# A change to a kernel

A Trainium2 kernel in Tile. Each change is traced through the code before it is run; then its result is given, and at the end why.

## The inputs

From the reference program:

~~~python
D_MODEL = 1024
BATCH = 1
SEQ = 256
DEPTH = 1
HEAD_DIM = 64
N_HEADS_FOX = 8
N_HEADS_MOBA = 8
FOX_WIDTH = N_HEADS_FOX * HEAD_DIM
MOBA_WIDTH = N_HEADS_MOBA * HEAD_DIM
MIX_WIDTH = FOX_WIDTH + MOBA_WIDTH
IN_WIDTH = 3 * FOX_WIDTH + 3 * MOBA_WIDTH + N_HEADS_FOX
Q_BLOCK = 128
MOBA_BLOCK = 256
MOBA_TOPK = 3
MOBA_Q_CHUNK = 64
NUM_BUCKETS = 32
MAX_DISTANCE = 128
N_EXPERTS = 32
TOP_K = 4
D_EXPERT = D_MODEL
SWIGLU_LIMIT = 7.0
SWIGLU_ALPHA = 1.702
EXPERT_ROW_BLOCK = 128
RMS_EPS = 1e-6
D_FF = 2816
F_GROUPS = 4
F_GROUP_CH = 128
F_WIDTH = F_GROUPS * F_GROUP_CH
DA_HEADS = 4
DA_HEAD_DIM = 64
DA_V_DIM = 2 * DA_HEAD_DIM
QK_WIDTH = DA_HEADS * 2 * DA_HEAD_DIM
V_WIDTH = DA_HEADS * DA_V_DIM
GATE_WIDTH = 2 * D_MODEL
IN_WIDTH_2 = F_WIDTH + 2 * QK_WIDTH + V_WIDTH + GATE_WIDTH
REL_BUCKETS = 32
REL_MAX_DIST = 128
NORM_EPS = 1e-6
SUBLN_EPS = 1e-5
_drawn_inputs = setup_inputs
def setup_inputs(seed=0):
    out = dict(first_inputs(seed))
    for name, value in second_inputs(seed + 1).items():
        if name != "x":
            out[name + "_2"] = value
    return out
def setup_inputs(seed=0):
    import zlib
    import numpy as np
    out = dict(_drawn_inputs(seed))
    spreads = {}
    factors = {'g_post_ffn': 3.39,
     'b_router': 2.841,
     'b_gate_up': 8.0,
     'b_down': 8.0,
     'ffn1_norm_2': 6.884,
     'mix_norm_2': 4.402,
     'lambda_q2_2': 37.52,
     'lambda_k2_2': 200.0,
     'subln_g_2': 179.325,
     'ffn2_norm_2': 29.562,
     'final_norm_2': 22.516,
     'rel_bias_2': 7.101,
     'lambda_k1_2': 4.118}
    for name, (base, spread) in spreads.items():
        noise = np.random.default_rng([zlib.crc32(name.encode()), seed]).standard_normal(out[name].shape)
        drawn = base * np.exp(spread * noise) if base else spread * noise
        out[name] = jnp.asarray(drawn.astype(out[name].dtype))
    for name, factor in factors.items():
        out[name] = (out[name] * factor).astype(out[name].dtype)
    return out
~~~

## The kernel

This version passes the check below. Parts that the changes do not touch are left out, as marked.

~~~python
import numpy as np
from contextlib import ExitStack
import concourse.bass as bass
import concourse.tile as tile
from concourse import mybir
import concourse._compat as _compat
def _quiet(msg, *args, **kwargs):
    pass
_compat.warn_once_per_call_stack = _quiet
_compat.log.warn_once_per_call_stack = _quiet
try:
    bass.log.warn_once_per_call_stack = _quiet
# ... lines 13 to 24 left out
T, D, KD = 256, 1024, 8
# ... lines 26 to 32 left out
for _name, _w in (("c", 8), ("b_ada", 48), ("g_pre_mix", 8), ("g_post_mix", 8), ("g_pre_ffn", 8),
                  ("g_post_ffn", 8), ("ffn1_norm_2", 8), ("mix_norm_2", 8), ("ffn2_norm_2", 8),
# ... lines 35 to 78 left out
def build(tc, A, out, dbg=None):
# ... lines 80 to 107 left out
    def add(key, src, cols=4096, parts=128):
# ... lines 109 to 142 left out
    tiles = {}
# ... lines 144 to 147 left out
    def fill():
        while state["issued"] < len(plan):
# ... lines 150 to 160 left out
            _, r, n = min(free)
# ... lines 162 to 183 left out
    def split(pool, src, shape, tag, bufs, pattern=None):
        hi = pool.tile(shape, F32R, name=tag + "h", bufs=bufs)
        lo = pool.tile(shape, F32R, name=tag + "l", bufs=bufs)
        nc.scalar.activation(hi, src, AF.Copy)
        nc.vector.tensor_tensor(lo, src, hi.bitcast(F32), op=OP.subtract)
        return hi, lo
    class Stream:
# ... lines 191 to 193 left out
        def _make(self, n, eng=None):
            while self.made < min(n, len(self.pieces)):
# ... lines 196 to 199 left out
                hi = self.pool.tile([128, 512], F32R, name="wh", bufs=self.bufs)
                lo = self.pool.tile([128, 512], F32R, name="wl", bufs=self.bufs)
                dh = hi
                dl = lo
                if len(src.shape) == 3:
                    dh = hi[:, :].rearrange("p (k n) -> p k n", k=src.shape[1])
                    dl = lo[:, :].rearrange("p (k n) -> p k n", k=src.shape[1])
# ... lines 207 to 210 left out
                self.t[self.made] = (hi, lo)
# ... lines 212 to 216 left out
        def ahead(self, n=None, eng=None):
            self._make(self.used + (self.bufs - 1 if n is None else n), eng)
# ... lines 219 to 247 left out
    pa = fa.enter_context(tc.tile_pool(name="pa", bufs=1, side="right"))
    fs = ExitStack()
    ps = fs.enter_context(tc.tile_pool(name="psa", bufs=2, space=PSUM))
    fp = ExitStack()
    pw = fp.enter_context(tc.tile_pool(name="pw", bufs=1, side="right"))
# ... lines 253 to 286 left out
    nc.vector.tensor_scalar(sg, sg, 1.0, None, op0=OP.add)
    nc.vector.reciprocal(sg, sg)
    nc.vector.tensor_mul(sg, V("c"), sg)
    nc.vector.tensor_copy(cs32[:, :, 5], sg)
    csb = pa.tile([128, 1024], F32, name="csb")
    for c in range(2):
        p = ps.tile([128, 512], F32, name="mm")
        for i in range(4):
            nc.tensor.matmul(p[:, 128 * i:128 * i + 128], lhsT=sg[:, 4 * c + i:4 * c + i + 1].to_broadcast([128, 128]),
                             rhs=ident, start=True, stop=True, skip_group_check=True)
        nc.vector.tensor_copy(csb[:, 512 * c:512 * c + 512], p)
    mod = keep.tile([128, 48], F32, name="mod")
    b_ada = V("b_ada")
    def ada_cols(j, i, col):
        w = chunk(("ada", j))[:, 2048 + 1024 * i:3072 + 1024 * i]
        nc.vector.tensor_tensor_reduce(out=w, in0=w, in1=csb, scale=1.0, scalar=0.0, op0=OP.mult, op1=OP.add,
                                       accum_out=mod[:, col:col + 1])
        if i == 1:
            release(("ada", j))
    ada_row = {}
    def ada_rows(j, r, tag="sc"):
        w = chunk(("ada", j))
        p = ps.tile([128, 256], F32, name=tag, bufs=2)
        for i in range(2):
            for g in range(4):
                k = 4 * i + g
                nc.tensor.matmul(p[32 * g:32 * g + 32], lhsT=cs32[:, k, 5 - r:37 - r], rhs=w[:, 256 * k:256 * k + 256],
                                 start=(i == 0), stop=(i == 1), skip_group_check=True)
        if r == 0:
            ada_row[0] = pa.tile([128, 256], F32, name="row", bufs=1)
            nc.scalar.activation(ada_row[0], p, AF.Copy)
        else:
            nc.vector.tensor_add(ada_row[0], ada_row[0], p)
    def ada_sum(n, dst, b, row=None, tag="sc", bufs=2):
        row = ada_row.pop(0) if row is None else row
        pm = ps.tile([128, 2, 8], F32, name=tag, bufs=bufs)
        for i in range(2):
            nc.tensor.matmul(pm[:, i, 0:n], lhsT=row[:, 128 * i:128 * i + 128], rhs=sel4[:, 0:n], start=True,
# ... lines 325 to 331 stand in the diff
    for k in range(KD):
        sumsq_tile(pa, pss, xT[:, k], k)
# ... lines 334 to 340 stand in the diff
    pieces = [w[k] for q in range(4) for w in (w0, w1) for k in (2 * q, 2 * q + 1)]
    pieces += [(None, lambda c, h=h: wf[:, 4 * h:4 * h + 4], False) for h in range(2)]
    pieces += krows(("win", 2), KD)
    pieces += krows(("win", 5), KD) + cols(("win", 3)) + cols(("win", 4))
    for k in range(KD):
        pieces += [(("wout", k // 4), lambda w, j=1024 * (k % 4) + 512 * c: w[:, j:j + 512], k % 4 == 3 and c == 1)
                   for c in range(2)]
    ws = Stream(pw, pieces, 4)
    first = [ps.tile([128, 2, T], F32, name="vv", bufs=2) for _ in range(2)]
    first += [ps.tile([128, 2, T], F32, name="mm") for _ in range(2)]
    def first_products(n, k):
        wh, wl = ws.get()
        for j in range(4):
            s = slice(128 * j, 128 * j + 128)
            mm3(first[2 * n + j // 2][:, j % 2], wh[:, s], wl[:, s], hh[:, k], hl[:, k], k == 0 and j % 2 == 0,
                k == KD - 1)
    gm = keep.tile([128, KD], F32, name="gm")
    hh = pw.tile([128, KD, T], F32R, name="big_h")
    hl = pw.tile([128, KD, T], F32R, name="big_l")
    def shift(q):
        ada_sum(1, *(t[:, 2 * q:2 * q + 2][:, :, None] for t in (mod, b_ada)))
    def normed(k):
        nc.vector.tensor_mul(xr[:, k], xT[:, k], rs)
    def scale(k):
        if k:
            ada_cols(k // 2, k % 2, 8 + k)
        s_ = mod[:, 8 + k:9 + k]
        nc.vector.tensor_add(s_, s_, b_ada[:, 8 + k:9 + k])
# ... lines 369 to 375 stand in the diff
        (nc.gpsimd if k else nc.vector).tensor_tensor(hl[:, k], ht.pop(k), hh[:, k].bitcast(F32), op=OP.subtract)
    def ahead(n):
        ws.ahead(min(n, 16 - ws.used))
    P = first_products
    seq = [(normed, 0), (normed, 1), (shift, 0), (scale, 0), (high, 0), (low, 0), (ahead, 1), (scale, 1), (high, 1),
           (low, 1), (ahead, 2)]
    seq += [(normed, k) for k in range(2, 6)] + [(ahead, 4), (P, 0, 0), (normed, 6), (normed, 7)]
    for q in range(4):
        k = 2 * q
        if q < 3:
            seq += [(ada_rows, q + 1, 0), (scale, k + 2)]
        if q:
            seq += [(P, 0, k)]
        if q < 3:
            seq += [(shift, q + 1), (high, k + 2), (low, k + 2), (scale, k + 3), (high, k + 3), (low, k + 3)]
        seq += [(P, 0, k + 1), (P, 1, k), (P, 1, k + 1), (ahead, 4)]
    for f, *a in seq:
        f(*a)
    def gain(name, sc0, g):
        a = keep.tile([128, KD], F32, name=name)
        nc.vector.scalar_tensor_tensor(a, mod[:, sc0:sc0 + 8], 1.0, V(g), op0=OP.add, op1=OP.mult)
        return a
    biasM = None
    def moba_table():
        nonlocal biasM
        biasM = keep.tile([128, 8, T], F32, name="bias8")
        pb = ps.tile([8, 384], F32, name="sc", bufs=2)
        nc.tensor.matmul(pb, lhsT=rb, rhs=oh, start=True, stop=True)
        tb = pa.tile([8, 384], F32, name="st", bufs=2)
        nc.vector.tensor_copy(tb, pb)
        tbd = dram.tile([16, 8, 384], F32, name="tbd")
        nc.sync.dma_start(tbd[:, :, :].rearrange("p h c -> h p c"), tb[:, None, :].to_broadcast([8, 16, 384]))
        tap = tbd[:, :, :]
        for i in range(8):
            nc.sync.dma_start(biasM[16 * i:16 * i + 16],
                              bass.AP(tensor=tap.tensor, offset=tap.offset + 127 - 16 * i,
                                      ap=[[3071, 16], [384, 8], [1, T]]))
    def moba_mask(i):
# ... lines 414 to 421 left out
    def proj_tile(st, p, bh, bl, kk=KD):
        for h in range(kk // 4):
# ... lines 424 to 428 left out
            st.ahead()
    def proj_tok(st, p, bh, bl, between=None):
        for k in range(KD):
            if between:
                between(k)
            wh, wl = st.get()
            for tt in range(2):
                s = slice(128 * tt, 128 * tt + 128)
                mm3(p[tt], bh[:, k, s], bl[:, k, s], wh, wl, k == 0, k == KD - 1)
            st.ahead()
        return p
    bg = keep.tile([128, 3072], BF, name="bg")
    def expert_bias(i):
        b = chunk(("bexp",)) if i < 8 else None
        s, r = zip(*((slice(384 * j, 384 * j + 384), rest[:, 384 * (j % 4):384 * (j % 4) + 384])
                     for j in (i, i - 1, i - 3)))
        if i < 8:
            nc.scalar.activation(bg[0:96, s[0]], b[0:96, s[0]], AF.Copy)
            nc.gpsimd.tensor_tensor(r[0][0:64], b[0:64, s[0]], bg[0:64, s[0]], op=OP.subtract)
        if 1 <= i < 9:
            nc.scalar.activation(bg[0:64, s[1]], r[1][0:64], AF.Copy)
            nc.gpsimd.tensor_tensor(r[1][0:32], r[1][0:32], bg[0:32, s[1]], op=OP.subtract)
        if i >= 3:
            nc.vector.tensor_copy(bg[0:32, s[2]], r[2][0:32])
        if i == 7:
            release(("bexp",))
    def q_tile(n, j):
        p = ps.tile([128, T], F32, name="mm")
        proj_tile(ws, p, hh, hl)
        nc.scalar.activation(qT[n][:, j], p, AF.Copy, scale=0.125)
    def k_tile(n, j):
        p = ps.tile([128, T], F32, name="mm")
        proj_tile(ws, p, hh, hl)
        nc.vector.tensor_copy(kT[n][:, j], p)
    proj_out("a")
    for j in range(2):
        nc.vector.tensor_copy(kT["a"][:, 2 * j:2 * j + 2], first[2 + j])
        nc.scalar.activation(qT["a"][:, 2 * j:2 * j + 2], first[j], AF.Copy, scale=0.125)
    for j in range(4):
        nc.gpsimd.tensor_copy(wf[:, :, 8 * j:8 * j + 8], wf8)
    ws.ahead()
# ... lines 470 to 476 stand in the diff
    nc.vector.tensor_scalar(z, pf[0:32], V("b_forget")[0:32], None, op0=OP.add)
    nc.vector.scalar_tensor_tensor(az, z, -1.0, z, op0=OP.mult, op1=OP.max)
    nc.scalar.activation(az, az, AF.Exp, scale=-1.0)
    nc.vector.tensor_scalar(az, az, 1.0, None, op0=OP.add)
    nc.scalar.activation(az, az, AF.Ln)
    nc.vector.scalar_tensor_tensor(z, z, 0.0, az, op0=OP.min, op1=OP.subtract)
    def cum_of(hd):
        cum[hd] = pf8.tile([32, T], F32R, name="cumS", bufs=2)
        nc.scalar.activation(cum[hd], cum["A"], AF.Copy, scale=sel32[0:32, hd:hd + 1])
    def forget_a():
        p = ps.tile([128, 2, 32], F32, name="sc", bufs=2)
        for tt in range(2):
            nc.tensor.transpose(p[:, tt], z[:, 128 * tt:128 * tt + 128], ident[0:32, 0:32])
        nc.vector.tensor_copy(lfT, p)
    def forget_b():
# ... lines 492 to 500 stand in the diff
        for i, o in ((0, cum["A"]), (3, cumB)):
            a, b, c = (ab[0:32, i + j:i + j + 1] for j in range(3))
            nc.vector.tensor_scalar(t, hi.bitcast(F32), a, c, op0=OP.mult, op1=OP.add)
            nc.vector.scalar_tensor_tensor(o, lo, b, t, op0=OP.mult, op1=OP.add)
        cum_of(0)
    def between(k):
        if k == 3:
            forget_a()
        if k == 5:
            forget_b()
        if k:
            expert_bias(k - 1)
    for tt, p in enumerate(proj_tok(ws, [ps.tile([128, 512], F32, name="mm") for _ in range(2)], hh, hl, between)):
        nc.vector.tensor_copy(vt["a"][:, tt], p)
    PT = {}
    def head(h):
        return ("a", h) if h < 8 else ("b", h - 8)
    def scores(h):
        n, hd = head(h)
        r0, tl = 64 * (hd % 2), hd // 2
        q, k = qT[n], kT[n]
        p = ps.tile([128, 2, T], F32, name="sc", bufs=2)
        fox = n == "a"
        if fox:
            cs = cum.pop(hd)
            if hd < 7:
                cum_of(hd + 1)
        for i, nk in enumerate((128, 256)):
            qs = slice(128 * i, 128 * i + 128)
            if fox:
                nc.tensor.matmul(p[:, i], lhsT=cs[:, qs], rhs=cumB, start=True, stop=False, skip_group_check=True)
            nc.tensor.matmul(p[:, i, 0:nk], lhsT=q[r0:r0 + 64, tl, qs], rhs=k[r0:r0 + 64, tl, 0:nk], start=not fox,
                             stop=True, skip_group_check=True)
        PT[h] = p
    def soft(h):
        p = PT[h]
        n, hd = head(h)
# ... lines 538 to 549 left out
    def trans(h):
        s, _ = PT[h]
# ... lines 552 to 559 left out
    def pv(h):
        n, hd = head(h)
        _, sm = PT.pop(h)
# ... lines 563 to 576 left out
    def mixT(j, tag="sc", bufs=2):
        _, mx = pmix.pop(j)
# ... lines 579 to 584 left out
    for h in range(8):
# ... lines 586 to 600 left out
        if h == 0:
            pvb = [ps.tile([128, 512], F32, name="vv", bufs=2) for _ in range(2)]
        if h < 2:
            for k in range(4 * h, 4 * h + 4):
                if k == 4 * h + 2:
                    soft(h)
                wh, wl = ws.get()
# ... lines 608 to 610 left out
                ws.ahead()
# ... lines 612 to 635 left out
    def out_products(n):
        for _ in range(n):
            k, c, tt = units.pop(0)
            if tt == 0:
                piece[c] = ws.get()
# ... lines 641 to 643 left out
            if tt == 1:
                ws.ahead()
# ... lines 646 to 681 left out
    for h in range(8, 17):
        if h > 8:
            trans(h - 1)
        if h < 16:
            scores(h)
            soft(h)
        if h == 8:
            mixT(2)
            trans(h - 1)
        if h < 12:
            ada_cols(4 + h // 2, h % 2, 16 + 4 * (h // 2) + h % 2)
        out_products({8: 2, 9: 2, 11: 2, 13: 2, 16: 2}.get(h, 4))
        j = {9: 3, 11: 4, 13: 5, 15: 6}.get(h)
        if j:
            mixT(j)
        if h in (8, 10):
            ada_rows(4 + h // 2, h // 2)
        if h == 12:
            modulation()
        pv(h - 1)
        if h == 8:
            fh.close()
            open_ring(1)
            fill()
        if h == 13:
            gtmb = pa.tile([128, D], F32, name="csb")
        if h in (13, 14):
            along([gtmb[:, 0:512], gtmb[:, 512:1024]], gtm, cs=(h - 13,))
        if h == 14:
            lgc = pa.tile([128, NE], F32, name="lgc")
            p = ps.tile([128, NE], F32, name="sc", bufs=2)
            for k in range(KD):
                nc.tensor.matmul(p, lhsT=mod[:, 24 + k:25 + k].to_broadcast([128, 128]), rhs=wr[:, k], start=(k == 0),
                                 stop=(k == KD - 1))
            nc.vector.tensor_add(lgc, p, V("b_router"))
        if h == 15:
            xt = pa.tile([128, 2, D], F32, name="qkb")
            nc.scalar.dma_start(xt, A["x"])
# ... lines 720 to 726 stand in the diff
            for tt in range(2):
                logits_sum(p[:, tt], r[:, 128 * tt:128 * tt + 128])
            nc.vector.tensor_copy(xw, p)
    out_products(1)
    mixT(7)
    units[-4:] = [(KD - 1, c, tt) for tt in range(2) for c in range(2)]
    out_products(5)
    fp.close()
    open_ring(1)
    open_ring(1)
    fill()
    dump("mod", mod)
    pa_ = ps.tile([128, 512], F32, name="pt", bufs=1)
    def ada_last(r, i):
        w = chunk(("ada", 10 + r))
        for g in range(4):
            k = 4 * i + g
            nc.tensor.matmul(pa_[32 * g:32 * g + 32], lhsT=cs32[:, k, 5 - r:37 - r], rhs=w[:, 512 * k:512 * k + 512],
                             start=(r + i == 0), stop=(r + i == 2), skip_group_check=True)
        if i:
            release(("ada", 10 + r))
    small_ = pa.tile([128, 12], F32, name="sg")
    ssq, rs1, rs2, rv, rn = (small_[:, 4 * i:4 * i + 4].rearrange("p (t c) -> p t c", t=2) if i == 0 else
                             small_[:, 2 * i + 2:2 * i + 4] for i in range(5))
    def squares(tt, c, src):
        junk = pa.tile([128, 512], BF, name="row", bufs=1)
        nc.scalar.activation(junk, src, AF.Square, scale=1.0 / 32.0, accum_out=ssq[:, tt, c:c + 1])
    def rstd1(dst, tt):
        r, v, n = (t[:, tt:tt + 1] for t in (dst, rv, rn))
        nc.vector.tensor_scalar(v, ssq[:, tt, 0:1], ssq[:, tt, 1:2], 1e-6, op0=OP.add, op1=OP.add)
        nc.scalar.activation(r, v, AF.Ln)
        nc.scalar.activation(r, r, AF.Exp, scale=-0.5)
    def newton(dst, tt):
        r, v, n = (t[:, tt:tt + 1] for t in (dst, rv, rn))
        nc.vector.scalar_tensor_tensor(n, r, -0.5, v, op0=OP.mult, op1=OP.mult)
        nc.vector.tensor_mul(n, n, r)
        nc.vector.scalar_tensor_tensor(r, n, 1.5, r, op0=OP.add, op1=OP.mult)
    h2t = keep.tile([128, 2, D], F32, name="bias8")
    lg, mk = lgk[:, 0:2], lgk[:, 2:4]
    def half(c):
        return slice(512 * c, 512 * c + 512)
    def gained(tt):
        for c in range(2):
            nc.vector.tensor_mul(h2t[:, tt, half(c)], wacc[c, tt], gtmb[:, half(c)])
    flip = {}
    def turned(tt, src):
        for c in range(2):
            p = flip[tt, c] = ps.tile([128, 4, 128], F32, name=("mm", "vv")[tt], bufs=2)
            for i in range(4):
                k = 4 * c + i
                nc.tensor.transpose(p[:, i], src[:, tt, 128 * k:128 * k + 128], ident)
    def taken(tt, eng):
        for c in range(2):
            d, p = xT[:, 4 * c:4 * c + 4, 128 * tt:128 * tt + 128], flip.pop((tt, c))
            if eng[c] == "a":
                nc.scalar.activation(d, p, AF.Copy)
            else:
                nc.vector.tensor_copy(d, p)
    def residual(tt):
        for c in range(2):
            nc.vector.scalar_tensor_tensor(xt[:, tt, half(c)], h2t[:, tt, half(c)], rs1[:, tt:tt + 1],
                                           xt[:, tt, half(c)], op0=OP.mult, op1=OP.add)
    def gain_h2(tt):
        for i in range(4):
            s = slice(256 * i, 256 * i + 256)
            nc.gpsimd.tensor_mul(h2t[:, tt, s], xt[:, tt, s], gfb[i])
    gfb = [pa.tile([128, 256], F32, name="mix", bufs=4) for _ in range(4)]
    pl = ps.tile([128, 2, NE], F32, name="mix", bufs=1)
    posm = keep.tile([128, 2, NE], F32, name="posm")
    gate = keep.tile([128, 2, NE], F32, name="gate")
    cnt = keep.tile([1, NE + 1], I32, name="cnt")
    def h2_rows(tt):
# ... lines 799 to 805 stand in the diff
    def logits_end(tt):
        logits_sum(pl[:, tt], lrow[:, 128 * tt:128 * tt + 128])
        nc.vector.scalar_tensor_tensor(lg[:, tt], pl[:, tt], rs1[:, tt:tt + 1], xw[:, tt], op0=OP.mult, op1=OP.add)
    squares(0, 0, wacc[0, 0])
    squares(0, 1, wacc[1, 0])
    gained(0)
    squares(1, 0, wacc[0, 1])
    rstd1(rs1, 0)
    gained(1)
    squares(1, 1, wacc[1, 1])
    newton(rs1, 0)
    rstd1(rs1, 1)
    along(gfb, gain_["f"])
    turned(0, h2t)
    taken(0, "aa")
    residual(0)
    newton(rs1, 1)
    ada_last(0, 0)
    turned(1, h2t)
    residual(1)
    squares(0, 0, xt[:, 0, half(0)])
    squares(0, 1, xt[:, 0, half(1)])
    gain_h2(0)
    rstd1(rs2, 0)
    squares(1, 0, xt[:, 1, half(0)])
    squares(1, 1, xt[:, 1, half(1)])
    gain_h2(1)
    taken(1, "vv")
    newton(rs2, 0)
    ada_last(0, 1)
    logits_of(0)
    ada_last(1, 0)
    logits_of(1)
    logits_end(0)
    rstd1(rs2, 1)
    turned(0, xt)
    taken(0, "aa")
    logits_end(1)
    shb = [None, None]
# ... lines 845 to 851 stand in the diff
        nc.vector.scalar_tensor_tensor(lg[:, tt], lg[:, tt], rs2[:, tt:tt + 1], lgc, op0=OP.mult, op1=OP.add)
    m8 = pa.tile([128, 2, 8], F32, name="m8")
    lr = pa.tile([128, 2, NE], F32, name="lr")
    nm2 = keep.tile([128, 2], F32, name="nm2")
    gs = keep.tile([128, 2], F32, name="gs")
    for tt in range(2):
        nc.vector.max(m8[:, tt], lg[:, tt])
        nc.vector.memset(m8[:, tt, 4:8], 3.0e38)
        nc.vector.match_replace(out=lr[:, tt], in_to_replace=m8[:, tt], in_values=lg[:, tt], imm_value=-3.0e38)
        nc.vector.tensor_tensor(mk[:, tt], lr[:, tt], lg[:, tt], op=OP.is_lt)
    nc.vector.tensor_scalar(nm2, m8[:, :, 0], -1.0, None, op0=OP.mult)
    pp = ps.tile([128, 2, NE], F32, name="mm", bufs=2)
    nc.tensor.matmul(pp[:, 0], lhsT=strict, rhs=mk[:, 0], start=True, stop=True, skip_group_check=True)
    nc.tensor.matmul(pp[:, 1], lhsT=ones, rhs=mk[:, 0], start=True, stop=False, skip_group_check=True)
    nc.tensor.matmul(pp[:, 1], lhsT=strict, rhs=mk[:, 1], start=False, stop=True, skip_group_check=True)
    pcnt = ps.tile([1, NE], F32, name="mm", bufs=2)
    for tt in range(2):
        nc.tensor.matmul(pcnt, lhsT=ones[:, 0:1], rhs=mk[:, tt], start=(tt == 0), stop=(tt == 1))
    m_, b_ = (t[:, 40:48].rearrange("p (j i) -> p i j", i=4) for t in (mod, b_ada))
    nc.vector.tensor_scalar(posm, mk, -BIG, BIG, op0=OP.mult, op1=OP.add)
    h2_rows(0)
    nc.vector.tensor_tensor(posm, posm, pp, op=OP.add)
    S0 = lgk[:, 4:8].rearrange("p (a b) e -> p a (b e)", a=2)
    for tt in range(2):
        nc.vector.tensor_scalar(S0[:, tt], iota[:, 0:SL], posm[:, tt, 0:1], None, op0=OP.is_equal)
    h2_rows(1)
    dump("h2t", h2t)
    nc.vector.tensor_copy(cnt[:, 0:NE], pcnt)
    nc.vector.tensor_reduce(cnt[:, NE:NE + 1], pcnt, axis=AX.X, op=OP.max)
    turned(1, xt)
    taken(1, "aa")
    dump("x1", xT)
    pm = ps.tile([128, 4, 2], F32, name="mix", bufs=1)
    for i in range(4):
        nc.tensor.matmul(pm[:, i], lhsT=rows[i // 2][:, 128 * (i % 2):128 * (i % 2) + 128], rhs=sel4[:, 0:2], start=True,
                         stop=True, skip_group_check=True)
    p = ps.tile([128, 4, 128], F32, name="pt", bufs=1)
    for tt in range(2):
# ... lines 890 to 902 left out
    ps = fm.enter_context(tc.tile_pool(name="pse", bufs=1, space=PSUM, reuse_waits="tile"))
# ... lines 904 to 909 left out
    def slots(e, r, pair=None, S=None):
# ... lines 911 to 990 left out
    def down(e, at, r=0):
        py = ps.tile([128, 512], F32, name="h", bufs=2)
# ... lines 993 to 1032 left out
    def slots_q(e, n, shape, tag, g=None):
        po = pe.tile([128, 2], F32, name="poz", bufs=1)
        nc.vector.tensor_scalar(po, posm[:, :, e], -64.0, None, op0=OP.add)
        S = pe.tile(shape, F32, name=tag, bufs=1)
# ... lines 1037 to 1042 left out
    def gather_q(e, xe, p):
        S = slots_q(e, 1, [128, 2, SL], "Sz")
# ... lines 1045 to 1078 left out
        at = pe.tile([128, 4, 64], F32, name="aTq")
# ... lines 1080 to 1099 left out
    def buckets():
# ... lines 1101 to 1105 left out
        def hl(t, shape, nm):
# ... lines 1107 to 1116 left out
            hi, lo = parts
            return hi, lo
# ... lines 1119 to 1182 left out
    for e in range(NE):
        if e == 2:
            close_ring()
            pl8 = fm.enter_context(tc.tile_pool(name="pl8", bufs=1, side="right", reuse_waits="tile"))
            buckets()
        if e == NE - 1:
            close_ring()
            close_ring()
            pws = fw.enter_context(tc.tile_pool(name="pws", bufs=1, reuse_waits="tile"))
            ws = Stream(pws, pieces, 8)
# ... lines 1193 to 1197 left out
        ahead = {}
        def further(ks):
            with tc.If(v > SL):
                if ks[0] < 0:
                    gather_q(e, xq, ahead["gq"])
                gate_up_q(e, xq, ahead["pq"], ks)
                if ks[-1] == KD - 1:
                    act_q(ahead["pq"], lq)
        def hook(j):
            if j == 1 and nxt and e > 2:
                ahead["x"] = gather(nxt[0])
            if j == 2 and nxt and e > 2:
                ahead["xe"] = gatherT(ahead["x"])
            if j == (2 if e > 2 else 0):
                ahead["gq"] = ps.tile([128, 2, T], F32, name="rot", bufs=2)
                ahead["pq"] = ps.tile([128, 512], F32, name="rot", bufs=2)
# ... lines 1214 to 1226 left out
        if e < 3:
            ahead["x"] = gather(nxt[0])
        xe = ahead.get("xe")
# ... lines 1230 to 1236 left out
        if e < 3:
            xe = gatherT(ahead["x"])
# ... lines 1239 to 1245 left out
        for _ in range(2):
# ... lines 1247 to 1251 left out
    with tc.If(v > 32 + SL):
        for e in range(NE):
            v = nc.values_load(cnt[0:1, e:e + 1], engines=full, min_val=0, max_val=T,
                               skip_runtime_bounds_check_because=why)
            with ExitStack() as st:
                for r in range(1, 4):
                    st.enter_context(tc.If(v > 32 + SL * r))
                    S, Sz = slots(e, r)
                    az = actT(gate_up(e, gatherT(gather(S), r), r), pl8.tile([128, 512], F32, name="aTz")[:, :].rearrange("p (a b) -> p a b", a=4))
                    combine(down(e, az, r), sgT(Sz, r))
    nc.scalar.preload_act_table_set(LNEXP)
    pss = ps.tile([128, T], F32, name="rot", bufs=2)
    sums = []
    for k in range(KD):
        nc.tensor.matmul(acc[k], lhsT=pair["y"][:, 128 * k:128 * k + 128], rhs=pend, start=False, stop=True,
                         skip_group_check=True)
        if k % 2:
            sq = pe.tile([128, 512], F32, name=("sig", "xe", "xe", "glu")[k // 2], bufs=1 + (1 < k < 6))[
                :, :].rearrange("p (i t) -> p i t", i=2)
            nc.scalar.activation(sq, acc2[k // 2], AF.Square)
            if 1 < k < KD - 1:
                nc.vector.tensor_add(sq, sq, sums)
            if k < KD - 1:
                sums = sq
    for n, q in enumerate((sums, sq)):
        for i in range(2):
            nc.tensor.matmul(pss, lhsT=ones, rhs=q[:, i], start=(n + i == 0), stop=(n + i == 2),
                             skip_group_check=True)
    ws.ahead(1)
    ws.ahead(2, nc.gpsimd)
    rs_y = keep.tile([128, KD, T], F32, name="bias8")[:, 0]
    v = pe.tile([128, 512], F32, name="lin", bufs=1)[:, 0:T]
    nc.vector.tensor_scalar(v, pss, 1.0 / D, 1e-6, op0=OP.mult, op1=OP.add)
    nc.scalar.activation(rs_y, v, AF.Ln)
    nc.scalar.activation(rs_y, rs_y, AF.Exp, scale=-0.5)
    ws.ahead(4, nc.gpsimd)
    dump("bias2", bias2)
    fm.close()
# ... lines 1290 to 1296 stand in the diff
        w = []
        def products(k):
            if k % 4 == 0:
                w[:] = [ws.get() for _ in range(4)]
            s = slice(128 * (k % 4), 128 * (k % 4) + 128)
            for t in range(4):
                mm3(p[t // 2][:, t % 2], w[t][0][:, s], w[t][1][:, s], xh[:, k], xl[:, k], k == 0 and t % 2 == 0,
                    k == KD - 1)
        if add:
            nc.scalar.preload_act_table_set(LNEXP)
        def low(k):
            nc.vector.scalar_tensor_tensor(xl[:, k], xT[:, k], V(g, k), xh[:, k].bitcast(F32), op0=OP.mult,
                                           op1=OP.subtract)
        for k in range(KD + 2):
            if k < KD:
                make_x(k)
                if not add and k == 2:
# ... lines 1314 to 1320 stand in the diff
                low(1)
            elif 3 < k < KD:
                low(k - 2)
            elif k == KD:
                low(KD - 2)
                low(KD - 1)
            if k < KD and k % 2 and add:
                if k > 1:
                    nc.gpsimd.tensor_add(sq, sq, sums)
                sums = sq
                if k == 5:
                    ws.ahead(6)
            if not add:
                if k > 1:
                    products(k - 2)
                if k % 2 and k > 1:
                    for i in range(2):
                        nc.tensor.matmul(pss, lhsT=ones, rhs=sums[:, i], start=(k + i == 3), stop=(k + i == KD + 2),
                                         skip_group_check=True)
                if k % 2:
                    sums = sq
                if k in (5, 8):
                    ws.ahead(4)
        if add:
            ws.ahead(8)
            for k in range(KD):
                products(k)
                if k == 5:
                    for i in range(2):
                        nc.tensor.matmul(pss, lhsT=ones, rhs=sums[:, i], start=(i == 0), stop=(i == 1),
                                         skip_group_check=True)
                    r = rstd_of(pb2, pss, D, 1e-6)
                    ws.ahead(4)
        else:
            r = rstd_of(pb2, pss, D, 1e-6)
        return p, r
    pf_now = None
    def half_down(pd, k):
        nc.vector.scalar_tensor_tensor(xT[:, k], pd[k], 0.5, xT[:, k], op0=OP.mult, op1=OP.add)
    def ffn(n, g, make_x, add):
        nonlocal pf_now
        fx = ExitStack()
# ... lines 1363 to 1369 stand in the diff
        pd = [pd.tile([128, 2, T], F32, name=f"pd{i}") for i in range(4)]
        pd = [pd[j // 2][:, j % 2] for j in range(KD)]
        act = {}
        def gu(t):
            p = pg.tile([128, 2, T], F32, name="gu", bufs=3)
            for i in range(2):
                proj_tile(ws, p[:, i], xh, xl)
            evac(t, p)
        def evac(t, p):
            a = pf_.tile([128, 2, T], F32, name="a", bufs=2)
            nc.vector.tensor_tensor(a, p, r[:, None, :].to_broadcast([128, 2, T]), op=OP.mult)
            s = pf_.tile([128, T], F32, name="sl", bufs=2)
            nc.scalar.activation(s, a[:, 0], AF.Silu)
            nc.vector.tensor_mul(a[:, 0], s, a[:, 1])
            act[t] = split(pf_, a[:, 0], [128, T], "act", 4)
        def dn(ts):
            for h in range(2):
                w = [ws.get() for _ in ts]
                if len(ts) > 1 and h == 1:
                    ws.ahead(4)
                for i in range(4):
                    j = 4 * h + i
                    c = slice(128 * i, 128 * i + 128)
                    for t, (wh, wl) in zip(ts, w):
# ... lines 1394 to 1402 stand in the diff
        dn([NFF - 2, NFF - 1])
        fx.close()
        return pd
    def mixer(make_x):
        fx = ExitStack()
# ... lines 1408 to 1414 stand in the diff
        dft, lam = dft[:, 0:1280], dft[:, 1280:1536]
        nc.gpsimd.dma_start(lam, A["lam"])
        nc.gpsimd.dma_start(dft, A["dft"])
        held = [rings[1]["pool"].tile([128, 4096], F32, name=f"ring{i}") for i in range(2)]
        q2, k2 = (held[0][:, i:i + 1024].rearrange("p (j t) -> p j t", j=4) for i in (0, 1024))
        v2, u2 = (held[0][:, i:i + 1024].rearrange("p (j t) -> p j t", j=2) for i in (2048, 3072))
        sig = held[1][:, :].rearrange("p (k i t) -> p k i t", k=KD, i=2)
        for j in range(4):
            nc.vector.scalar_tensor_tensor(q2[:, j], first[j // 2][:, j % 2], 0.125, r, op0=OP.mult, op1=OP.mult)
        ws.ahead()
        lm = pmx.tile([128, 2], F32, name="lm")
        lscr = pmx.tile([128, 64], F32, name="lscr")
        for i in range(2):
            nc.vector.scalar_tensor_tensor(lscr, lam[:, 128 * i:128 * i + 64], 1.0, lam[:, 128 * i + 64:128 * i + 128],
                                           op0=OP.mult, op1=OP.mult, accum_out=lm[:, i:i + 1])
        nc.scalar.activation(lm, lm, AF.Exp)
        nlam = pmx.tile([128, 1], F32, name="nlam")
        nc.vector.tensor_scalar(nlam, lm[:, 0:1], lm[:, 1:2], 0.2, op0=OP.subtract, op1=OP.add)
        nc.vector.tensor_scalar(nlam, nlam, -1.0, None, op0=OP.mult)
        sub = pmx.tile([128, 1], F32, name="sub")
        nc.vector.tensor_scalar(sub, V("subln_g_2"), 1.0 - (0.8 - 0.6), None, op0=OP.mult)
        def pt(evac):
            p = pg.tile([128, 2, T], F32, name="gu", bufs=3)[:, 0]
            proj_tile(ws, p, xh, xl)
            evac(p)
        def ptok(dst):
            p = [pg.tile([128, 512], F32, name="gu", bufs=3) for _ in range(2)]
            for tt, p in enumerate(proj_tok(ws, p, xh, xl)):
                nc.scalar.activation(dst[:, tt], p, AF.Copy, scale=rt[:, tt:tt + 1])
        att = {}
        def sc2(h, qt):
            pr = []
            sm = pmx.tile([128, 2], F32, name="sm2", bufs=3)
            nm = pmx.tile([128, 2], F32, name="nm2", bufs=3)
            pps = [ps_.tile([128, T], F32, name="sc", bufs=2) for _ in range(2)]
            for m in range(2):
                nc.tensor.matmul(pps[m], lhsT=q2[64 * m:64 * m + 64, h, 128 * qt:128 * qt + 128],
                                 rhs=k2[64 * m:64 * m + 64, h, :], start=True, stop=True)
            for m in range(2):
                s = pmx.tile([128, T], F32, name="s2", bufs=5)
# ... lines 1455 to 1466 left out
        def pa(h):
            p = ps_.tile([128, 2, T], F32, name="at", bufs=1)
# ... lines 1469 to 1472 left out
            at_[h] = pmx.tile([128, 2, T], F32, name="atT", bufs=2)
            nc.scalar.activation(at_[h], p, AF.Copy)
        def pb(h):
# ... lines 1476 to 1480 left out
            sq = pb2.tile([128, 2, T], F32, name="sq", bufs=2)[:, 0]
            nc.scalar.activation(sq, po, AF.Square)
            o = pmx.tile([128, T], F32, name="o", bufs=2)
            nc.vector.tensor_scalar(o, po, sub, None, op0=OP.mult)
            o_[h] = (o, sq)
        def pc(h):
            o, sq = o_.pop(h)
            po = pg.tile([128, T], F32, name="ss", bufs=1)
            nc.tensor.matmul(po, lhsT=ones, rhs=sq, start=True, stop=True, skip_group_check=True)
            ro = rstd_of(pmx, po, 128, 1e-5)
# ... lines 1491 to 1493 left out
        yh = pmx.tile([128, 4, T], F32R, name="yh")
        yl = pmx.tile([128, 4, T], F32R, name="yl")
        def fa(g):
            c = dft
            p = ps_.tile([128, 2, T], F32, name="at", bufs=1)
# ... lines 1499 to 1503 left out
            at_[g] = pmx.tile([128, 2, T], F32, name="atT", bufs=2)
# ... lines 1505 to 1526 left out
        prt = ps_.tile([128, 2, T], F32, name="at", bufs=1)
        for tt in range(2):
            nc.tensor.transpose(prt[:, tt, 0:128], r[:, 128 * tt:128 * tt + 128], ident)
        rt = pmx.tile([128, 2], F32, name="rt")
# ... lines 1531 to 1548 left out
        gh = pb2.tile([128, KD, T], F32R, name="big_h")
        gl = pb2.tile([128, KD, T], F32R, name="big_l")
# ... lines 1551 to 1555 left out
        for nt in range(KD):
            p = pg.tile([128, 2, T], F32, name="gu", bufs=3)
            proj_tile(ws, p[:, 0], yh, yl, 4)
            proj_tile(ws, p[:, 1], oh, ol, 4)
            m = pmx.tile([128, 2, T], F32, name="atT", bufs=2)
# ... lines 1561 to 1578 left out
    def out_proj(k):
        if k == 0:
            pp = [pg.tile([128, 2, T], F32, name="gu", bufs=3) for _ in range(2)]
            for t in range(4):
                po[t] = pp[t // 2][:, t % 2]
                wh, wl = ws.get()
# ... lines 1585 to 1587 left out
                ws.ahead()
        if k < 4:
            wh, wl = ws.get()
# ... lines 1591 to 1593 left out
            ws.ahead()
        else:
            po[k] = pg.tile([128, 2, T], F32, name="gu", bufs=3)[:, 0]
            proj_tile(ws, po[k], gh, gl)
# ... lines 1598 to 1601 left out
    xg = pb2.tile([128, KD, T], F32, name="big_h")
    for k in range(KD):
        half_down(pd, k)
        if k % 2:
            sq = pb2.tile([128, 2, T], F32, name="sq", bufs=2)
            nc.scalar.activation(sq, xT[:, k - 1:k + 1], AF.Square)
            if k > 1:
                nc.vector.tensor_add(sq, sq, sums)
            sums = sq
# ... lines 1611 to 1615 left out
    rs = rstd_of(pb2, pss, D, 1e-6, lambda: pb2.tile([128, 2, T], F32, name="sq", bufs=2)[:, 0])
# ... lines 1617 to 1633 left out
def _layout(inp):
# ... lines 1635 to 1638 left out
    cols = {n: _perpart(f[n].reshape(-1)) for n in
            ("c", "b_ada", "g_pre_mix", "g_post_mix", "g_pre_ffn", "g_post_ffn", "ffn1_norm_2", "mix_norm_2",
# ... lines 1641 to 1691 left out
~~~

## The check

Each version is built for the chip and then run in the instruction-level simulator with its race detector on. The run must end, and the outputs must be finite and agree with the reference within bounds. A version can fail by a data race, a semaphore race, a deadlock, NaN or inf, wrong values, a read of memory that it has not written, or a refusal by the build. The simulator fills memory that was never written with NaN and refuses most reads of bytes that still belong to an earlier tile. Tile gives a tile its slot at its first write; tiles of one tag take their slots in the order in which the code first writes them, while other ready work may be reordered; a deadlock over slots is found when the kernel is built.

## Change 1, to the kernel above

~~~diff
--- before.py
+++ after.py
@@ -325,7 +325,7 @@
                              stop=True, skip_group_check=True)
         nc.vector.tensor_add(dst, pm[:, :, 0:n], b)
     def sumsq_tile(pool, pst, src, k, n=KD, eng="act"):
-        sq = pool.tile([128, T], F32, name="sq", bufs=3)
+        sq = pool.tile([128, T], F32, name="sq", bufs=2)
         nc.scalar.activation(sq, src, AF.Square)
         nc.tensor.matmul(pst, lhsT=ones, rhs=sq, start=(k == 0), stop=(k == n - 1), skip_group_check=True)
     pss = ps.tile([128, T], F32, name="sc", bufs=2)
@@ -334,7 +334,7 @@
     ada_rows(0, 0)
     def newton():
         ada_cols(0, 0, 8)
-        return pa.tile([128, T], F32, name="sq", bufs=3)
+        return pa.tile([128, T], F32, name="sq", bufs=2)
     rs = rstd_of(pa, pss, D, 1e-6, newton)
     xr = pa.tile([128, KD, T], F32, name="qkb")
     w0, w1 = (krows(("win", j), KD) for j in range(2))
@@ -369,7 +369,7 @@
         nc.vector.scalar_tensor_tensor(gm[:, k:k + 1], s_, 1.0, V("g_pre_mix")[:, k:k + 1], op0=OP.add, op1=OP.mult)
     ht = {}
     def high(k):
-        ht[k] = pa.tile([128, T], F32, name="sq", bufs=3)
+        ht[k] = pa.tile([128, T], F32, name="sq", bufs=2)
         nc.scalar.activation(ht[k], xr[:, k], AF.Identity, bias=mod[:, k:k + 1], scale=gm[:, k:k + 1])
         nc.scalar.activation(hh[:, k], ht[k], AF.Copy)
     def low(k):
@@ -470,7 +470,7 @@
     pf = ps.tile([128, T], F32, name="mm")
     proj_tile(ws, pf, hh, hl)
     z = pf8.tile([32, T], F32, name="z")
-    az = pa.tile([32, T], F32, name="sq", bufs=3)
+    az = pa.tile([32, T], F32, name="sq", bufs=2)
     lfT = pf8.tile([128, 2, 32], F32, name="lfT")
     cum = {}
     cumB = pf8.tile([32, T], F32R, name="cumB")
@@ -492,9 +492,9 @@
         pc = ps.tile([32, T], F32, name="sc", bufs=2)
         for tt in range(2):
             nc.tensor.matmul(pc, lhsT=lfT[:, tt], rhs=tri[:, T * tt:T * tt + T], start=(tt == 0), stop=(tt == 1))
-        hi = pa.tile([32, T], F32R, name="sq", bufs=3)
-        lo = pa.tile([32, T], F32, name="sq", bufs=3)
-        t = pa.tile([32, T], F32, name="sq", bufs=3)
+        hi = pa.tile([32, T], F32R, name="sq", bufs=2)
+        lo = pa.tile([32, T], F32, name="sq", bufs=2)
+        t = pa.tile([32, T], F32, name="sq", bufs=2)
         cum["A"] = pf8.tile([32, T], F32, name="z")
         nc.scalar.activation(hi, pc, AF.Copy)
         nc.vector.tensor_tensor(lo, pc, hi.bitcast(F32), op=OP.subtract)
@@ -720,7 +720,7 @@
             lgk = keep.tile([128, KD, NE], F32, name="wr")
             xw = lgk[:, 4:6]
             p = logits_rows(slice(0, T), "sc", 2)
-            r = pa.tile([128, T], F32, name="sq", bufs=3)
+            r = pa.tile([128, T], F32, name="sq", bufs=2)
             nc.vector.tensor_copy(r, p)
         if h == 16:
             p = ps.tile([128, 2, NE], F32, name="sc", bufs=2)
@@ -799,7 +799,7 @@
         for c in range(2):
             nc.vector.scalar_tensor_tensor(h2t[:, tt, half(c)], h2t[:, tt, half(c)], rs2[:, tt:tt + 1], shb[c],
                                            op0=OP.mult, op1=OP.add)
-    lrow = pa.tile([128, T], F32, name="sq", bufs=3)
+    lrow = pa.tile([128, T], F32, name="sq", bufs=2)
     def logits_of(tt):
         t = slice(128 * tt, 128 * tt + 128)
         nc.vector.tensor_copy(lrow[:, t], logits_rows(t, "sc", 2))
@@ -845,7 +845,7 @@
     along(shb, mod[:, 24:32])
     newton(rs2, 1)
     ada_last(1, 1)
-    rows = [pa.tile([128, 256], F32, name="sq", bufs=3) for _ in range(2)]
+    rows = [pa.tile([128, 256], F32, name="sq", bufs=2) for _ in range(2)]
     for i in range(2):
         nc.scalar.activation(rows[i], pa_[:, 256 * i:256 * i + 256], AF.Copy)
     for tt in range(2):
@@ -1290,7 +1290,7 @@
     fb = ExitStack()
     pb2 = fb.enter_context(tc.tile_pool(name="pb2", bufs=1, side="right", reuse_waits="tile"))
     pg = fb.enter_context(tc.tile_pool(name="pg", bufs=1, space=PSUM, reuse_waits="tile"))
-    def begin(xh, xl, g, make_x, add):
+    def begin(xh, xl, g, make_x, add, third):
         sums = None
         p = [pg.tile([128, 2, T], F32, name="gu", bufs=3) for _ in range(2)]
         pss = pg.tile([128, T], F32, name="ss", bufs=1)
@@ -1314,7 +1314,7 @@
                     ws.ahead(6)
                 nc.scalar.activation(xh[:, k], xT[:, k], AF.Copy, scale=V(g, k))
                 if k % 2:
-                    sq = pb2.tile([128, 2, T], F32, name="sq", bufs=2)
+                    sq = third() if k == 5 else pb2.tile([128, 2, T], F32, name="sq", bufs=2)
                     nc.scalar.activation(sq, xT[:, k - 1:k + 1], AF.Square)
             if k == 1:
                 low(0)
@@ -1363,7 +1363,7 @@
         pf_now = pf_ = fx.enter_context(tc.tile_pool(name="pf" + n, bufs=1, side="right", reuse_waits="tile"))
         xhl = rings[1]["pool"].tile([128, 4096], F32R, name="ring0")
         xh, xl = (xhl[:, i:i + 2048].rearrange("p (k t) -> p k t", k=KD) for i in (0, 2048))
-        first, r = begin(xh, xl, g, make_x, add)
+        first, r = begin(xh, xl, g, make_x, add, lambda: pf_.tile([128, 2, T], F32, name="a", bufs=2))
         big.close()
         pd = big.enter_context(tc.tile_pool(name="pd" + n, bufs=1, space=PSUM, side="right",
                                             reuse_waits="tile"))
@@ -1394,9 +1394,9 @@
                         mm3(pd[j], wh[:, c], wl[:, c], *act[t], t == 0 and j % 2 == 0, t == NFF - 1)
                 if len(ts) == 1:
                     ws.ahead()
+        ws.ahead()
         for t in range(2):
             evac(t, first[t])
-        ws.ahead()
         for t in range(2, NFF):
             gu(t)
             dn([t - 2])
@@ -1408,7 +1408,8 @@
         pmx = fx.enter_context(tc.tile_pool(name="pmx", bufs=1, side="right", reuse_waits="tile"))
         xh = pb2.tile([128, KD, T], F32R, name="big_h")
         xl = pb2.tile([128, KD, T], F32R, name="big_l")
-        first, r = begin(xh, xl, "mix_norm_2", make_x, True)
+        first, r = begin(xh, xl, "mix_norm_2", make_x, True,
+                         lambda: pmx.tile([128, 2, T], F32, name="atT", bufs=2))
         big.close()
         ps_ = big.enter_context(tc.tile_pool(name="psm", bufs=2, space=PSUM, side="right", reuse_waits="tile"))
         dft = keep.tile([128, 1536], F32, name="bg")
~~~

### Trace

1. The diff, hunk by hunk.
 - `sumsq_tile`, `newton`, `high`: tag `sq` in pool `pa`, `bufs` 3 to 2.
 - `az`: same tag, 3 to 2.
 - `forget_b`: `hi`, `lo`, `t`, same tag, 3 to 2.
 - `r` at `h == 15`, then `lrow`, then the two `rows`: same tag, 3 to 2.
 - `begin` gains a parameter `third`. At `k == 5` the sum-of-squares tile comes from `third()` instead of tag `sq` of `pb2`.
 - `ffn` passes a lambda making tag `a` of `pf_` (`bufs=2`). `mixer` passes one making tag `atT` of `pmx` (`bufs=2`).
 - In `ffn`, `ws.ahead()` moves from after the two `evac` calls to before them.

2. `sumsq_tile`, eight trips with two slots. Each trip writes `sq` by `nc.scalar.activation(sq, src, AF.Square)` and reads it in one matmul into `pst`. At k=0 slot 0 is used and at k=1 slot 1. At k=2 the write waits for the matmul of k=0, which depends only on its own square. At k=7 the write waits for the matmul of k=5. The matmul writes the PSUM tile `pss`, which was allocated outside the tag. Every wait points at an earlier, independent instruction, so this place closes.

3. `newton` for `rstd_of` returns one tile of the tag, written after the eight squares. The body of `rstd_of` is not printed. Its `pss` operand needs all eight matmuls, which also free both slots, so one tile finds room.

4. `high` and `low`. `ht[k]` is written by the Identity activation, read by the Copy into `hh[:, k]`, and read last by `ht.pop(k)` in `low`. In `seq` each `(high, k)` is followed by `(low, k)` before the next `high`, so at most one tile is wanted at a time. For k=2 the holders are k=0 and k=1. The release of k=0 needs `low(0)`, which reads `ht[0]` and `hh[:, 0]`, both already written, so nothing runs in a circle. The last trip, k=7, waits on `low(5)` in the same way. The cost is time only.

5. `az`: it is written by `nc.vector.scalar_tensor_tensor(az, z, -1.0, z, ...)`, altered in place, and last read by `nc.vector.scalar_tensor_tensor(z, z, 0.0, az, ...)`. One tile is live, and its predecessors are the `ht` tiles of k=6 and k=7, both finished by then. It closes.

6. `forget_b`: how many tiles of the tag are live at once? The first writes, in order, are:
 - `nc.scalar.activation(hi, pc, AF.Copy)`, which takes a slot.
 - `nc.vector.tensor_tensor(lo, pc, hi.bitcast(F32), op=OP.subtract)`, which takes another.
 - `nc.vector.tensor_scalar(t, hi.bitcast(F32), a, c, ...)` in the first loop trip, which needs a third.

 The earlier holders are the `ht` tile of k=7 and `az`. With two slots, `hi` displaces the older of them and `lo` the other. Then both slots belong to `hi` and `lo`.

7. Which instruction could free a slot for `t`? The loop is `for i, o in ((0, cum["A"]), (3, cumB))`.
 - Trip i=0: `tensor_scalar(t, hi, ...)`, then `scalar_tensor_tensor(o, lo, b, t, ...)`.
 - Trip i=3: `tensor_scalar(t, hi, ...)` again, then `scalar_tensor_tensor(o, lo, b, t, ...)` into `cumB`.

 The last reader of `hi` is the `tensor_scalar` of trip i=3, which overwrites `t` after trip i=0 has read it. The last reader of `lo` is the final `scalar_tensor_tensor`, which reads `t`. Both releases therefore come after the first write of `t`, and that write cannot start without a slot from one of those releases. This is a circle.

8. Could something break the circle? `t` is a separate `pa.tile` call with its own slot, not an alias of `hi` or `lo`. `bitcast` makes only a view of `hi`. The tag is shared across all its tiles, and every printed `pa` use of `sq` now says `bufs=2`, so no printed line keeps a third slot. Reordering cannot help, because the last reader of `hi` overwrites `t` after trip i=0 has read it, and the last reader of `lo` reads `t`. `forget_b` is called at `k == 5` of `between` on every build. With the former three slots, `hi`, `lo` and `t` fitted exactly, which agrees with the count in step 6.

9. `r` at `h == 15`: it is written from `logits_rows` and read by `logits_sum` at `h == 16`. One tile is live. `lrow` follows, written by `logits_of(0)` and `logits_of(1)` and last read by `logits_end(1)`. The two `rows` are written after `ada_last(1, 1)`, when `logits_end(1)` has been issued. The first takes the slot of `r`, and the second waits for `lrow`, whose readers do not depend on `rows`. These close.

10. `begin` with `third`. At k=5 `sq` is written whole by `nc.scalar.activation(sq, xT[:, k - 1:k + 1], AF.Square)`, shape [128, 2, T], so nothing unwritten is read. With `add`, `nc.gpsimd.tensor_add(sq, sq, sums)` uses SBUF only, which is legal for that engine; the k=5 tile is read at k=7 and then free. Without `add`, it is read by the ones matmuls at a later odd trip. `pf_` and `pmx` are opened before `begin`, and tags `a` and `atT` hold [128, 2, T] tiles already, so there is no new space. The first `evac` takes the second slot of `a`; the second waits for the square's readers, which come earlier. It closes.

11. `ws.ahead()` before `evac`: it makes pieces in slots whose releases depend on earlier products, while `evac` reads `first` and `r`. The inner lines of `_make` are partly left out, but no dependency on `evac` is printed. It closes on the printed lines.

12. Weighing: steps 2 to 5 and 9 to 11 close. Steps 6 to 8 leave a circular wait that holds on every schedule: the first write of `t` needs a slot that only later readers of `hi` and `lo`, themselves behind `t`, can give back. It should be met while the slots are scheduled, before any value is computed. The forecast is a deadlock over slots of tag `sq`, found when the kernel is built.

Verdict before the run: it deadlocks (chance of passing: 2 in 100).

### Result

The version deadlocked.

~~~text
DeadlockException: Deadlock detected!
Tile sq_729 (needed by I-733, InstTensorScalarPtr from kernel.py::503) is waiting for a slot of tag 'sq' (without tag= or offset=, a tile's tag is its name) of pool 'pa' (bufs=2); all of that tag's slots are held by sq_727, sq_728.
Tile ring0_800 (needed by I-801, InstDMACopy from kernel.py::174) is waiting for a slot of tag 'ring0' (without tag= or offset=, a tile's tag is its name) of pool 'ring1' (bufs=1); all of that tag's slots are held by ring0_378.
If the tiles on a line above must be live at the same time, raise bufs= for their tag or give some of them another tag.
  line 1688, in kernel: with tile.TileContext(nc) as tc:
~~~

## Trying a fix

Steps 6 to 8 found this: sq_729 is t, first written by I-733 at line 503, and sq_727 and sq_728 are hi and lo. One repair is to give t room outside tag sq; tag row has the same size, and its printed earlier users are finished.

~~~diff
--- before.py
+++ after.py
@@ -495,5 +495,5 @@
         hi = pa.tile([32, T], F32R, name="sq", bufs=2)
         lo = pa.tile([32, T], F32, name="sq", bufs=2)
-        t = pa.tile([32, T], F32, name="sq", bufs=2)
+        t = pa.tile([32, T], F32, name="row", bufs=1)
         cum["A"] = pf8.tile([32, T], F32, name="z")
         nc.scalar.activation(hi, pc, AF.Copy)
~~~

With t in tag row, hi and lo fill the two sq slots and the circle is gone. The tile needs 1 KiB per partition, as ada_row does, so no space is added. The last ada_row of seq is consumed by shift(3), before forget_b, and later row tiles wait only for readers of t. The risk is a row or sq tile live in left-out lines, or a later fault that this deadlock hid. A pass is likely. Chance of passing: 83 in 100.

The patched version passed the check.

The pass confirms that `hi` and `lo` fit two `sq` slots once `t` takes tag `row`, and that nothing hidden behind the deadlock fails the check; it was not run on a chip. The patch cures the fault for the check and keeps the whole change but `t`'s tag. It gives up a little freedom: `t` and the next `row` tile share one slot. The guess-free part is the printed `row` users; the left-out ones were only run, not read.

## Why change 1 failed

The rule is that a tag needs at least as many slots as it has tiles, the newest one included, whose last uses cannot run before the first write of the newest one. It follows from a tile taking its slot at its first write and giving it back after its last use. A last use that only stands later in the code, on another engine, and waits for nothing behind that write, directly or through work written before it on its engine, does not by itself close a circle. Before the change, the third slot of `sq` protected `forget_b`.

The line about `ring0_800` is likely a consequence: it went away with the circle over `sq`, though no line of `ring0` was patched.

On a chip. The build stops while the instructions are being ordered, so no program exists and nothing reaches a chip.

The trace in hindsight. The forecast was right, and steps 6 to 8 decided it and hold. Step 3 rested on the body of `rstd_of`, which is left out, and step 11 on `_make`, which is printed only in part. The patched version keeps two slots at all printed places of tag `sq` in `pa`, the `third` tiles in `begin` and the moved `ws.ahead()`. Its pass therefore bears out steps 2 to 5 and 9 to 11 together for the check; no run tested one of them alone.

To carry over. When a change lowers `bufs` of a shared tag, find the place where most tiles of that tag are live together, and check that the last use of some tile that holds a slot can run without waiting, directly or through other work, for the first write of the next tile.
